# A change to a kernel

A Trainium2 kernel in Tile. Each change is traced through the code before it is run; then its result is given, and at the end why.

## The inputs

From the reference program:

~~~python
D_MODEL = 1024
BATCH = 1
SEQ = 1024
DEPTH = 1
N_META = 16
ATT_HEAD_DIM = 64
ATT_HEADS = D_MODEL // 128
ATT_WIDTH = ATT_HEADS * ATT_HEAD_DIM
Q_BLOCK = 128
SSM_WIDTH = D_MODEL // 2
SSM_GROUP_CH = 16
SSM_GROUPS = SSM_WIDTH // SSM_GROUP_CH
SSM_STATE = 64
DT_MIN = 0.001
DT_MAX = 0.1
IN_COLS = 3 * ATT_WIDTH + SSM_WIDTH + 2 * D_MODEL
MOE_GROUPS = 4
EXPERTS_PER_GROUP = 8
N_EXPERTS = MOE_GROUPS * EXPERTS_PER_GROUP
INNER_TOP_K = 2
EXPERT_FF = D_MODEL // 2
MOE_BLOCK = 128
RMS_EPS = 1e-6
NEG_BIG = -1e30
kernel_name = "hybrid_stickbreak_s5_hmoe_block"
_drawn_inputs = setup_inputs
def setup_inputs(seed: int = 0) -> dict:
    key = jax.random.key(seed)
    ks = jax.random.split(key, 32)
    nrm = jax.random.normal
    f32 = jnp.float32
    D, G, P, C, S = D_MODEL, SSM_GROUPS, SSM_STATE, SSM_GROUP_CH, SSM_WIDTH
    lam_im0 = math.pi * jnp.arange(P, dtype=f32)
    return {
        "x": nrm(ks[0], (BATCH, SEQ, D), f32),
        "meta_tokens": nrm(ks[1], (N_META, D), f32),
        "norm_mix_g": 1.0 + 0.01 * nrm(ks[2], (DEPTH, D), f32),
        "w_in": nrm(ks[3], (DEPTH, D, IN_COLS), f32) * D ** -0.5,
        "ssm_lambda_re": -0.5 + 0.01 * nrm(ks[4], (DEPTH, G, P), f32),
        "ssm_lambda_im": lam_im0 + 0.01 * nrm(ks[5], (DEPTH, G, P), f32),
        "ssm_log_dt": jax.random.uniform(ks[6], (DEPTH, G), f32, math.log(DT_MIN), math.log(DT_MAX)),
        "ssm_b_re": nrm(ks[7], (DEPTH, G, P, C), f32) * (2 * C) ** -0.5,
        "ssm_b_im": nrm(ks[8], (DEPTH, G, P, C), f32) * (2 * C) ** -0.5,
        "ssm_c_re": nrm(ks[9], (DEPTH, G, C, P), f32) * P ** -0.5,
        "ssm_c_im": nrm(ks[10], (DEPTH, G, C, P), f32) * P ** -0.5,
        "ssm_d": nrm(ks[11], (DEPTH, S), f32),
        "ssm_glu_w": nrm(ks[12], (DEPTH, S, S), f32) * S ** -0.5,
        "ssm_glu_b": 0.01 * nrm(ks[13], (DEPTH, S), f32),
        "w_branch_attn": nrm(ks[14], (DEPTH, ATT_WIDTH, D), f32) * ATT_WIDTH ** -0.5,
        "w_branch_ssm": nrm(ks[15], (DEPTH, S, D), f32) * S ** -0.5,
        "w_out": nrm(ks[16], (DEPTH, D, D), f32) * D ** -0.5,
        "norm_ffn_g": 1.0 + 0.01 * nrm(ks[17], (DEPTH, D), f32),
        "router_group_w": nrm(ks[18], (DEPTH, D, MOE_GROUPS), f32) * D ** -0.5,
        "router_group_b": 0.01 * nrm(ks[19], (DEPTH, MOE_GROUPS), f32),
        "router_expert_w": nrm(ks[20], (DEPTH, D, N_EXPERTS), f32) * D ** -0.5,
        "router_expert_b": 0.01 * nrm(ks[21], (DEPTH, N_EXPERTS), f32),
        "expert_w1": nrm(ks[22], (DEPTH, N_EXPERTS, D, EXPERT_FF), f32) * D ** -0.5,
        "expert_w3": nrm(ks[23], (DEPTH, N_EXPERTS, D, EXPERT_FF), f32) * D ** -0.5,
        "expert_w2": nrm(ks[24], (DEPTH, N_EXPERTS, EXPERT_FF, D), f32) * EXPERT_FF ** -0.5,
        "norm_final_g": 1.0 + 0.01 * nrm(ks[25], (D,), f32),
    }
def setup_inputs(seed=0):
    import zlib
    import numpy as np
    out = dict(_drawn_inputs(seed))
    spreads = {}
    factors = {'meta_tokens': 4.266,
     'norm_mix_g': 3.888,
     'ssm_lambda_re': 8.0,
     'ssm_glu_b': 7.956,
     'norm_ffn_g': 2.861,
     'router_group_b': 3.491,
     'router_expert_b': 4.307,
     'norm_final_g': 5.606}
    for name, (base, spread) in spreads.items():
        noise = np.random.default_rng([zlib.crc32(name.encode()), seed]).standard_normal(out[name].shape)
        drawn = base * np.exp(spread * noise) if base else spread * noise
        out[name] = jnp.asarray(drawn.astype(out[name].dtype))
    for name, factor in factors.items():
        out[name] = (out[name] * factor).astype(out[name].dtype)
    return out
~~~

## The kernel

This version passes the check below. Parts that the changes do not touch are left out, as marked.

~~~python
import math
from itertools import chain, islice
from contextlib import ExitStack
import numpy as np
import concourse.bass as bass
import concourse.tile as tile
from concourse import mybir
from concourse._compat import with_exitstack
from concourse.masks import make_identity
F32 = mybir.dt.float32
F32R = mybir.dt.float32r
BF = mybir.dt.bfloat16
I32 = mybir.dt.int32
AF = mybir.ActivationFunctionType
OP = mybir.AluOpType
PSUM = bass.MemoryType.PSUM
DRAM = bass.MemoryType.DRAM
D = 1024
S = 1024
NM = 16
L = S + NM
NT = S // 128
KD = D // 128
HD = 64
G = 32
CH = 16
T = 8
NCH = L // T
NE = 32
FF = 512
EPS = 1e-6
BIG = 1.0e30
RN = 12582912.0
OOB = 1 << 24
SSM_STEPS = 24
MR = 6
CH3 = ((0, 352), (352, 696), (696, 1040))
CHV = ((0, 272), (272, 656), (656, 1040))
CH2 = ((NM, NM + 512), (NM + 512, L))
def _f(ap):
    return ap.bitcast(F32)
def weave(main, fill, n_main, n_fill):
    done = 0
    for k in range(n_main):
        next(main, None)
        while done * n_main < (k + 1) * n_fill:
            next(fill, None)
            done += 1
def drain(*gens):
    for g in gens:
        for _ in g:
            pass
@with_exitstack
def tile_block(ctx, tc, i, out):
    nc = tc.nc
    V, A, P = nc.vector, nc.scalar, nc.gpsimd
    def pool(c, name, bufs=1, side=None, **kw):
        return c.enter_context(tc.tile_pool(name=name, bufs=bufs, side=side, reuse_waits="tile", **kw))
    def bcast(src, n):
        return bass.AP(tensor=src.tensor, offset=src.offset, ap=[[0, 128], [1, n]])
    con = pool(ctx, "con")
    dr = pool(ctx, "dr", space=DRAM)
    ident = con.tile([128, 128], F32, name="ident")
    make_identity(nc, ident)
    u_d = dr.tile([512, T, NCH], F32, name="u_d")
    y_d = dr.tile([512, T, 128], F32, name="y_d")
    attn_d = dr.tile([512, S], F32, name="attn_d")
    gate_d = dr.tile([2 * D, S], F32, name="gate_d")
    h2_d = dr.tile([S, D], F32, name="h2_d")
    hn_d = dr.tile([S, D], F32, name="hn_d")
    tab_d = dr.tile([1024, NE * 4], I32, name="tab_d")
    ye_d = dr.tile([2 * S, D], F32, name="ye_d")
    def split(h, l, src, heng=None, leng=None):
        (A if heng is None else heng).copy(h, src)
        (V if leng is None else leng).tensor_sub(l, src, _f(h))
    def rstd(p, r, ss, part=None):
        n, w = ss.shape
        a = p.tile([128, w], F32, name=f"rs_a{w}")[:n]
        b = p.tile([128, w], F32, name=f"rs_b{w}")[:n]
        t = p.tile([128, w], I32, name=f"rs_t{w}")[:n]
# ... lines 81 to 88 left out
    def scale(other, dst, x, r, g):
        if other:
            A.activation(dst, x, AF.Copy, scale=r)
            P.tensor_mul(dst, dst, g)
        else:
            V.scalar_tensor_tensor(dst, x, r, g, op0=OP.mult, op1=OP.mult)
    def mm3(ps, wh, wl, xh, xl, first, last):
        nc.tensor.matmul(ps, lhsT=wh, rhs=xh, start=first, stop=False)
        nc.tensor.matmul(ps, lhsT=wh, rhs=xl, start=False, stop=False)
        nc.tensor.matmul(ps, lhsT=wl, rhs=xh, start=False, stop=last)
    with ExitStack() as ca:
# ... lines 100 to 102 left out
        def load_w(srcs, pl=wp, bufs=2):
            r = wp.tile([128, 8, 128], F32, name="wr", bufs=2)
            k0 = 0
            for s in srcs:
                n = s.shape[1]
                nc.sync.dma_start(r[:, k0:k0 + n, :], s)
                k0 += n
            h = pl.tile([128, 8, 128], F32R, name="wh", bufs=bufs)
            l = pl.tile([128, 8, 128], F32R, name="wl", bufs=bufs)
            split(h[:, :k0], l[:, :k0], r[:, :k0])
            return h, l
        win = i["w_in"].rearrange("(k p) c -> p k c", p=128)
        gb = con.tile([128, 4], F32, name="glb")
        ei = con.tile([128, 128], I32, name="ei")
        with ExitStack() as cx:
            xp = pool(cx, "xp", side="right")
            xh = xp.tile([128, KD, L], F32R, name="xh")
            xl = xp.tile([128, KD, L], F32R, name="xl")
            gp = pool(cx, "gp", bufs=2, side="right")
            def proj(col, chunks, evac):
                h, l = load_w([win[:, :, col:col + 128]])
                for n0, n1 in chunks:
                    t = ps.tile([128, 512], F32, name="mm", bufs=2)
                    for k in range(KD):
                        mm3(t[:, :n1 - n0], h[:, k, :], l[:, k, :], xh[:, k, n0:n1], xl[:, k, n0:n1], k == 0, k == KD - 1)
                    evac(t, n0, n1)
                    yield
            def gates(ms):
                for m in ms:
                    def ev_g(t, n0, n1):
                        gt = gp.tile([128, 512], F32, name="gt")
                        A.activation(gt, t, AF.Sigmoid)
                        nc.sync.dma_start(gate_d[m * 128:m * 128 + 128, n0 - NM:n1 - NM], gt)
                    yield from proj(2048 + m * 128, CH2, ev_g)
            gen = gates(range(16))
            with ExitStack() as c2:
                par = pool(c2, "par")
                with ExitStack() as c1:
                    p = pool(c1, "n1", bufs=2)
                    g = p.tile([128, D], F32, name="g", bufs=1)
                    def norms(lu, mark):
                        ss = p.tile([128, NT + 1], F32, name="ss", bufs=1)
                        r = p.tile([128, NT + 1], F32, name="rr", bufs=1)
                        V.memset(ss, 1.0)
                        for t0, t1 in ((0, 2), (2, 5), (5, 9)):
                            xs = {}
                            for t in range(t0, t1):
                                n = 128 if t else NM
                                x = xs[t] = p.tile([128, D], F32, name="x", bufs=6)
# ... lines 152 to 154 left out
                                sq = p.tile([128, D], BF, name="sq", bufs=1)
# ... lines 156 to 158 left out
                            for t in range(t0, t1):
                                n, c0 = (128, NM + (t - 1) * 128) if t else (NM, 0)
                                xn = p.tile([128, D], F32, name="xn", bufs=2)
                                scale(t % 3, xn[:n], xs[t][:n], r[:n, t:t + 1], g[:n])
                                for hf in range(2):
                                    tp = ps.tile([128, 4, 128], F32, name="tr", bufs=3)
# ... lines 165 to 172 left out
                    def load_u():
                        for b in range(4):
                            U.append(load_w([win[:, :, 1536 + b * 128:1664 + b * 128]], p, UB))
                            ut.append(p.tile([128, T, NCH], F32, name="ut", bufs=4))
                            yield
                    def ssm_in():
                        for n0, n1 in CHV:
                            for b in range(4):
                                t = ps.tile([128, 512], F32, name="mm", bufs=2)
                                for k in range(KD):
                                    mm3(t[:, :n1 - n0], U[b][0][:, k, :], U[b][1][:, k, :], xh[:, k, n0:n1], xl[:, k, n0:n1],
                                        k == 0, k == KD - 1)
                                A.copy(ut[b][:, :, n0 // T:n1 // T], t[:, :n1 - n0].rearrange("p (c t) -> p t c", t=T))
                                if n1 == L:
                                    nc.sync.dma_start(u_d[b * 128:b * 128 + 128], ut[b])
                                yield
                    prep, U, ut, mark = {}, [], [], []
                    UB, PRE = 4, 0
# ... lines 191 to 220 left out
        with ExitStack() as c4:
            c5 = ExitStack()
            p = pool(c5, "br", side="right")
            ah, al, sh, sl = (p.tile([128, 4, S], F32R, name=n) for n in ("ah", "al", "sh", "sl"))
            with ExitStack() as c6:
# ... lines 226 to 228 left out
                def loads():
                    for k in range(3):
                        for q in range(2):
                            a = at.tile([128, 512], F32, name="y", bufs=2)
                            c = slice(q * 512, q * 512 + 512)
                            nc.sync.dma_start(a, attn_d[k * 128:k * 128 + 128, c])
                            split(ah[:, k, c], al[:, k, c], a)
                            yield
# ... lines 237 to 241 left out
            M = [[[mp.tile([128, 4, 512], F32R, name=n, bufs=b) for _ in range(2)]
# ... lines 243 to 245 left out
            W = [None, None]
            def load_wo(hf):
                W[hf] = [[wop[hf].tile([128, 4, 512], F32R, name="w", bufs=4) for _ in range(2)] for _ in range(2)]
                for q in range(4):
                    h, l = W[hf][q // 2]
                    r = wp.tile([128, 2, 512], F32, name="wr", bufs=2)
                    nc.sync.dma_start(r, wo[:, 2 * q:2 * q + 2, hf * 512:hf * 512 + 512])
                    split(h[:, q % 2 * 2:q % 2 * 2 + 2], l[:, q % 2 * 2:q % 2 * 2 + 2], r)
                    yield
# ... lines 255 to 258 left out
            for m in range(KD):
                h, l = load_w([wb[:, :, m * 128:m * 128 + 128], wa[:, :, m * 128:m * 128 + 128]])
                T2 = []
                for q in range(2):
                    c = slice(q * 512, q * 512 + 512)
                    t = ps.tile([128, 512], F32, name="qk", bufs=2)
# ... lines 265 to 267 left out
                for q in range(2):
                    c = slice(q * 512, q * 512 + 512)
                    ga = p.tile([128, 512], F32, name="ga")
                    gb = p.tile([128, 512], F32, name="gb")
# ... lines 272 to 274 left out
                    t = ps.tile([128, 512], F32, name="mm", bufs=2)
# ... lines 276 to 290 left out
def ssm_prep(tc, p, i, bcast, out):
    nc = tc.nc
    V, A, P = nc.vector, nc.scalar, nc.gpsimd
    def W(name, shape=(128, G), dt=F32, bufs=1):
        return p.tile(list(shape), dt, name=name, bufs=bufs)
# ... lines 296 to 303 left out
    def rnd(o, x, scale):
        V.tensor_scalar(o, x, scale, RN, op0=OP.mult, op1=OP.add)
        V.tensor_scalar(o, o, -RN, None, op0=OP.add)
# ... lines 307 to 408 left out
    def b16(t):
        return t[:, :, None].to_broadcast([128, G, CH])
# ... lines 411 to 420 left out
def ssm(tc, p, ps, ident, u_d, y_d, prep):
    nc = tc.nc
    V, A, P = nc.vector, nc.scalar, nc.gpsimd
    c, s, Lr, Li, d8, BA, BB, C1, C2, sg, nsg, dd = (
        prep[n] for n in ("c", "s", "Lr", "Li", "d8", "BA", "BB", "C1", "C2", "sg", "nsg", "dd"))
    def W(name, shape=(128, G), dt=F32, bufs=1):
        return p.tile(list(shape), dt, name=name, bufs=bufs)
    N = NCH - 1
    for blk in range(4):
        gs = slice(8 * blk, 8 * blk + 8)
        def bj(t, n):
            return t[:, gs, None, :].to_broadcast([128, 8, n, CH])
        def lj(t, n, rev=False):
            v = t[:, 0:n, gs]
            if rev:
                v = v[:, ::-1, :]
            return v.rearrange("p j g -> p g j")[:, :, :, None].to_broadcast([128, 8, n, CH])
        yield
        RC, RS = W("RC", (128, 8, N), bufs=2), W("RS", (128, 8, N), bufs=2)
# ... lines 440 to 465 left out
        E = W("E", (128, 8, 128), bufs=2)
        for g0 in (0, 4):
            tp = ps.tile([128, 4, 128], F32, name="tr", bufs=3)
# ... lines 469 to 471 left out
        KP = W("KP", (CH, 8, 2, 128))
        P.memset(KP[:, :, 0], 0.0)
        for g0 in (0, 4):
            tp = ps.tile([128, 4, 128], F32, name="tr", bufs=3)
# ... lines 476 to 482 left out
        M = W("M", (128, 8, 128), bufs=2)
# ... lines 484 to 487 left out
        U = W("U", (128, 8, NCH), bufs=2)
# ... lines 489 to 493 left out
        for g0, g1 in ((0, 3), (3, 6), (6, 8)):
            bp = ps.tile([128, 3, N], F32, name="qk", bufs=2)
# ... lines 496 to 511 left out
        Y = W("Y", (128, 8, 128), bufs=1)
        for h in range(2):
            yp = ps.tile([128, 512], F32, name="qk", bufs=2).rearrange("p (a b) -> p a b", a=4)
# ... lines 515 to 528 left out
def glu(tc, p, ps, i, load_w, mm3, split, gb, y_d, sh, sl):
    nc = tc.nc
    V, A, P = nc.vector, nc.scalar, nc.gpsimd
    yh = p.tile([128, 4, S], F32R, name="yh", bufs=1)
    yl = p.tile([128, 4, S], F32R, name="yl", bufs=1)
    yd = y_d.rearrange("f t c -> f (t c)")
    def load(k, q):
        y = p.tile([128, 512], F32, name="y", bufs=2)
        nc.sync.dma_start(y, yd[k * 128:k * 128 + 128, q * 512:q * 512 + 512])
        return y
# ... lines 539 to 544 left out
    for m in range(4):
        h, l = load_w([wg[:, :, m * 128:m * 128 + 128]])
        for q in range(2):
            y = load(m, q)
            t = ps.tile([128, 512], F32, name="mm", bufs=2)
# ... lines 550 to 552 left out
            sg = p.tile([128, 512], F32, name="sg", bufs=1)
# ... lines 554 to 558 left out
def att_proj(tc, p, pq, ps, proj, ident, hp, st):
    nc = tc.nc
    V, A, P = nc.vector, nc.scalar, nc.gpsimd
    if True:
        qs = [pq.tile([128, S], F32R, name="qs", bufs=2) for _ in range(2)]
        k1 = [pq.tile([128, L], F32R, name="kh", bufs=2) for _ in range(2)]
        k2 = [pq.tile([128, L], F32R, name="kl", bufs=2) for _ in range(2)]
        def ev_q(t, n0, n1):
            n, m = n1 - n0, n0 - NM
            for e in range(2):
                a, b = slice(64 * e, 64 * e + 64), slice(64 - 64 * e, 128 - 64 * e)
                A.copy(qs[e][a, m:m + n], t[a, :n])
                V.tensor_sub(qs[e][b, m:m + n], t[a, :n], _f(qs[e][a, m:m + n]))
        def ev_k(t, n0, n1):
            n = n1 - n0
            for e in range(2):
                a, b = slice(64 * e, 64 * e + 64), slice(64 - 64 * e, 128 - 64 * e)
                A.copy(k1[e][a, n0:n1], t[a, :n])
                A.copy(k1[e][b, n0:n1], t[a, :n])
                V.tensor_sub(k2[e][a, n0:n1], t[a, :n], _f(k1[e][a, n0:n1]))
                V.tensor_sub(k2[e][b, n0:n1], t[a, :n], _f(k1[e][a, n0:n1]))
        Vt = pq.tile([128, 9, 2, 2, HD], F32R, name="V", bufs=1)
        def ev_v(t, n0, n1):
            vf = p.tile([128, 384], F32, name="vf")
            A.copy(vf[:, :n1 - n0], t[:, :n1 - n0])
            tp = ps.tile([128, 4, 2, HD], F32, name="tr", bufs=3)
# ... lines 585 to 599 left out
def att_pair(tc, p, ps, ident, hp, st, attn_d, ah=None, al=None):
    nc = tc.nc
    V, A, P = nc.vector, nc.scalar, nc.gpsimd
    qs, k1, k2, Vt = st[hp]
    if True:
        for e in range(2):
            for j in range(4):
                wts = []
                for qi in (2 * j, 2 * j + 1):
                    W = NM + 128 * (qi + 1)
                    be = p.tile([128, L], F32, name="be", bufs=4)
                    pr = p.tile([128, L], F32, name="pr", bufs=2)
                    nch = (W + 511) // 512
                    step = -(-W // nch // 8) * 8
                    for c0 in range(0, W, step):
                        c1 = min(W, c0 + step)
                        z = ps.tile([128, 512], F32, name="qk", bufs=2)
                        q = qs[e][:, qi * 128:qi * 128 + 128]
                        nc.tensor.matmul(z[:, :c1 - c0], lhsT=q, rhs=k1[e][:, c0:c1], start=True, stop=False)
                        nc.tensor.matmul(z[:, :c1 - c0], lhsT=q, rhs=k2[e][:, c0:c1], start=False, stop=True)
                        A.activation(be[:, c0:c1], z[:, :c1 - c0], AF.Sigmoid, scale=HD ** -0.5)
                    P.affine_select(out=be[:, W - 128:W], in_=be[:, W - 128:W], pattern=[[-1, 128]], base=0,
                                    channel_multiplier=1, compare_op=OP.is_gt, fill=0.0)
                    V.tensor_scalar(pr[:, :W], be[:, :W], -1.0, 1.0, op0=OP.mult, op1=OP.add)
                    rv = pr[:, :W][:, ::-1]
                    V.tensor_tensor_scan(rv, rv, rv, 1.0, op0=OP.mult, op1=OP.bypass)
                    P.tensor_mul(be[:, :W - 1], be[:, :W - 1], pr[:, 1:W])
                    wts.append(be)
                po = ps.tile([128, 512], F32, name="pv", bufs=1)[:, :256]
                q1 = 2 * j + 1
                items = [(8, 2)] + [(kt, 2) for kt in range(q1)] + [(q1, 1)]
                for b0 in range(0, len(items), 2):
                    blk = items[b0:b0 + 2]
                    tp = ps.tile([128, 2, 2, 128], F32, name="tr", bufs=3)
                    wh = p.tile([128, 2, 2, 128], F32R, name="wth", bufs=3)
                    wl = p.tile([128, 2, 2, 128], F32R, name="wtl", bufs=3)
                    for s, (kt, nq) in enumerate(blk):
                        n = 128 if kt < 8 else NM
                        c0 = NM + kt * 128 if kt < 8 else 0
                        for q in range(2 - nq, 2):
                            nc.tensor.transpose(tp[:n, s, q], wts[q][:, c0:c0 + n], ident)
                    reg = [(128 if kt < 8 else NM, s, 2 - nq) for s, (kt, nq) in enumerate(blk)]
                    if len(reg) == 2 and reg[0][0] == 128 and reg[1][2] == 0:
                        reg = [(128, slice(0, 2), slice(0, 2))]
                    else:
                        reg = [(n, slice(s, s + 1), slice(a, 2)) for n, s, a in reg]
                    for n, s, q in reg:
                        A.copy(wh[:n, s, q], tp[:n, s, q])
                        V.tensor_sub(wl[:n, s, q], tp[:n, s, q], _f(wh[:n, s, q]))
                    for s, (kt, nq) in enumerate(blk):
                        n = 128 if kt < 8 else NM
                        for r, t in enumerate((wh, wl)):
                            nc.tensor.matmul(po[:, (2 - nq) * 128:256], lhsT=Vt[:n, kt, e].rearrange("p a b -> p (a b)"),
                                             rhs=t[:n, s, 2 - nq:2].rearrange("p a b -> p (a b)"),
                                             start=(b0 + s == 0 and r == 0), stop=(b0 + s == len(items) - 1 and r == 1),
                                             skip_group_check=True)
                c = slice(j * 256, j * 256 + 256)
                if ah is None:
                    ao = p.tile([64, 256], F32, name="ao")
                    A.copy(ao, po[64:128, :])
                    V.tensor_add(ao, po[0:64, :], ao)
                    nc.sync.dma_start(attn_d[(2 * hp + e) * 64:(2 * hp + e) * 64 + 64, c], ao)
                else:
                    r, o = slice(64 * e, 64 * e + 64), slice(64 - 64 * e, 128 - 64 * e)
                    ao = p.tile([128, 256], F32, name="ao2", bufs=1)
                    A.copy(ao[o], po[64:128, :])
                    V.tensor_add(ao[o], po[0:64, :], ao[o])
                    A.copy(ah[r, hp, c], ao[o])
                    V.tensor_sub(al[r, hp, c], ao[o], _f(ah[r, hp, c]))
                yield
def out_proj(tc, c4, pool, ps, i, ident, M, W, h2_d, hn_d, tab_d, rstd, scale, split, bcast, con):
    nc = tc.nc
    V, A, P = nc.vector, nc.scalar, nc.gpsimd
    p = pool(c4, "op", bufs=2)
    tri = con.tile([128, 128], BF, name="tri")
    ones = con.tile([128, 128], BF, name="ones")
    V.memset(ones, 1.0)
    P.affine_select(out=tri, in_=ones, pattern=[[1, 128]], base=0, channel_multiplier=-1, compare_op=OP.is_gt, fill=0.0)
    ie = con.tile([128, NE], F32, name="ie")
    P.iota(ie, pattern=[[1, NE]], base=-64, channel_multiplier=0, allow_small_or_imprecise_dtypes=True)
    eg = con.tile([128, 4, 8], F32, name="eg")
    P.iota(eg, pattern=[[1, 4], [0, 8]], base=-64, channel_multiplier=0, allow_small_or_imprecise_dtypes=True)
    tokf = con.tile([128, NT], F32, name="tokf")
    P.iota(tokf, pattern=[[128, NT]], base=0, channel_multiplier=1, allow_small_or_imprecise_dtypes=True)
    pay = con.tile([128, NT, 2, 4], I32, name="pay")
    P.iota(pay, pattern=[[128, NT], [0, 2], [0, 4]], base=0, channel_multiplier=1)
    rb = con.tile([128, 36], F32, name="rb")
    nc.scalar.dma_start(rb, bcast(i["router_b"], 36))
    rw = con.tile([128, KD, 36], F32, name="rw")
    nc.scalar.dma_start(rw, i["router_w"].rearrange("(k p) c -> p k c", p=128))
    gc = con.tile([128, KD], F32, name="gc")
    nc.scalar.dma_start(gc, i["norm_ffn_gc"])
    V.tensor_mul(rw, rw, gc[:, :, None].to_broadcast([128, KD, 36]))
    g2 = p.tile([128, D], F32, name="g2", bufs=1)
    nc.scalar.dma_start(g2, bcast(i["norm_ffn_g"], D))
    OH = con.tile([128, NT, NE], BF, name="OH")
    puts = []
    for t in range(NT):
        ts = slice(t * 128, t * 128 + 128)
        h2 = p.tile([128, D], F32, name="h2")
        nc.sync.dma_start(h2, i["x"][ts, :])
        c = slice(t % 4 * 128, t % 4 * 128 + 128)
        ss = p.tile([128, 2], F32, name="ss")
        r = p.tile([128, 1], F32, name="rs_r")
        sq = p.tile([128, D], F32, name="hn")
        lp = ps.tile([128, 512], F32, name="pv", bufs=1)
        for hf in range(2):
            cs = slice(hf * 512, hf * 512 + 512)
            o = ps.tile([128, 512], F32, name="mm", bufs=2)
            for k in range(KD):
                h, l = (x[:, k % 4] for x in W[hf][k // 4])
                mh, ml = (x[:, k % 4, c] for x in M[t // 4][k // 4])
                nc.tensor.matmul(o, lhsT=mh, rhs=h, start=(k == 0), stop=False)
                nc.tensor.matmul(o, lhsT=mh, rhs=l, start=False, stop=False)
                nc.tensor.matmul(o, lhsT=ml, rhs=h, start=False, stop=(k == KD - 1))
            V.tensor_add(h2[:, cs], h2[:, cs], o)
            A.activation(sq[:, cs], h2[:, cs], AF.Square, accum_out=ss[:, hf:hf + 1])
            tp = ps.tile([128, 4, 128], F32, name="tr", bufs=3)
            for k in range(4):
                nc.tensor.transpose(tp[:, k], h2[:, (hf * 4 + k) * 128:(hf * 4 + k) * 128 + 128], ident)
            hT = p.tile([128, 4, 128], F32, name="hT", bufs=2)
            A.copy(hT, tp)
            for k in range(4):
                nc.tensor.matmul(lp[:, :36], lhsT=hT[:, k], rhs=rw[:, hf * 4 + k], start=(hf + k == 0), stop=(hf * k == 3))
            if hf == 0:
                V.tensor_scalar(ss[:, 0:1], ss[:, 0:1], 1.0 / D, EPS, op0=OP.mult, op1=OP.add)
        rstd(p, r, ss[:, 1:2], ss[:, 0:1])
        hold = route(nc, tc, p, ps, t, lp, r, rb, ie, eg, tri, ones, OH, tokf, pay, tab_d, puts)
        nc.sync.dma_start(h2_d[ts, :], h2)
        scale(1, sq, h2, r, g2)
        nc.sync.dma_start(hn_d[ts, :], sq)
    tab = con.tile([128, NE, 4], I32, name="tab")
    got = nc.sync.dma_start(tab, tab_d[0:128].rearrange("p (e w) -> p e w", w=4))
    lp = ps.tile([128, 512], F32, name="qk", bufs=2)
    for t in range(NT):
        nc.tensor.matmul(lp[:, :NE], lhsT=ones, rhs=OH[:, t], start=(t == 0), stop=(t == NT - 1))
    ov = con.tile([128, NE], F32, name="ov")
    cum = con.tile([128, NE], F32, name="cum")
    one = con.tile([128, NE], F32, name="one")
    nov = con.tile([128, 1], I32, name="nov")
    V.memset(one, 1.0)
    V.tensor_scalar(ov, lp[:, :NE], 1.0 / 128, -1.0 / 128 - 127.0 / 256, op0=OP.mult, op1=OP.add)
    V.tensor_scalar(ov, ov, RN, None, op0=OP.add)
    V.tensor_scalar(ov, ov, -RN, 0.0, op0=OP.add, op1=OP.max)
    V.tensor_tensor_scan(cum, one, ov, 0.0, op0=OP.mult, op1=OP.add)
    tk = con.tile([128, NE], F32, name="tk")
    with tc.issue_after(V.tensor_copy(tk, tab[:, :, 0]).ins):
        V.tensor_copy(nov, cum[:, NE - 1:NE])
    return dict(tab=tab, ov=ov, cum=cum, nov=nov, tk=tk, hold=hold, got=got.ins)
def route(nc, tc, p, ps, t, lp, r, rb, ie, eg, tri, ones, OH, tokf, pay, tab_d, puts):
    V, A, P = nc.vector, nc.scalar, nc.gpsimd
    X = mybir.AxisListType.X
    def w(name, n, dt=F32):
        return p.tile([128, n], dt, name=name)
    lg = w("lg", 36)
    V.scalar_tensor_tensor(lg, lp[:, :36], r, rb, op0=OP.mult, op1=OP.add)
    gl, el = lg[:, 0:4], lg[:, 4:36]
    mx, c = w("mx", 4), w("c_", 4)
    cd, em, oh1, oh2, pf = w("cd", NE), w("em", NE), w("oh1", NE), w("oh2", NE), w("pf", NE)
    def first_max(vals, n, m, c):
        V.tensor_reduce(m, vals, axis=X, op=OP.max)
        V.scalar_tensor_tensor(cd[:, :n], vals, m, ie[:, :n], op0=OP.is_equal, op1=OP.mult)
        V.tensor_reduce(c, cd[:, :n], axis=X, op=OP.min)
    first_max(gl, 4, mx[:, 0:1], c[:, 0:1])
    V.tensor_scalar(em, eg.rearrange("p a b -> p (a b)"), c[:, 0:1], -BIG, op0=OP.not_equal, op1=OP.mult)
    V.tensor_add(em, em, el)
    first_max(em, NE, mx[:, 1:2], c[:, 1:2])
    V.tensor_scalar(oh1, ie, c[:, 1:2], None, op0=OP.is_equal)
    V.scalar_tensor_tensor(em, oh1, -4 * BIG, em, op0=OP.mult, op1=OP.add)
    first_max(em, NE, mx[:, 2:3], c[:, 2:3])
    V.tensor_scalar(oh2, ie, c[:, 2:3], None, op0=OP.is_equal)
    V.tensor_add(OH[:, t], oh1, oh2)
    rp = ps.tile([128, 512], F32, name="qk", bufs=2)
    for s in range(t):
        nc.tensor.matmul(rp[:, :NE], lhsT=ones, rhs=OH[:, s], start=(s == 0), stop=False)
    nc.tensor.matmul(rp[:, :NE], lhsT=tri, rhs=OH[:, t], start=(t == 0), stop=True)
    V.tensor_scalar(c[:, 3:4], c[:, 1:2], c[:, 2:3], float(S), op0=OP.is_gt, op1=OP.mult)
    V.tensor_scalar(pay[:, t, 0, 1:2], c[:, 3:4], tokf[:, t:t + 1], None, op0=OP.add)
    V.tensor_scalar(c[:, 3:4], c[:, 3:4], -1.0, float(S), op0=OP.mult, op1=OP.add)
    V.tensor_scalar(pay[:, t, 1, 1:2], c[:, 3:4], tokf[:, t:t + 1], None, op0=OP.add)
    dl, sa, sb = w("dl", 5), w("sa", 5), w("sb", 5)
    V.tensor_scalar(dl[:, :4], gl, mx[:, 0:1], None, op0=OP.subtract)
    V.tensor_sub(dl[:, 4:5], mx[:, 2:3], mx[:, 1:2])
    A.activation(sa, dl, AF.Sigmoid)
    A.activation(sb, dl, AF.Sigmoid, scale=-1.0)
    V.reciprocal(dl[:, :4], sb[:, :4])
    V.tensor_mul(dl[:, :4], dl[:, :4], sa[:, :4])
    V.tensor_reduce(mx[:, 3:4], dl[:, :4], axis=X, op=OP.add)
    V.reciprocal(mx[:, 3:4], mx[:, 3:4])
    V.tensor_mul(_f(pay[:, t, 0, 2:3]), sb[:, 4:5], mx[:, 3:4])
    V.tensor_mul(_f(pay[:, t, 1, 2:3]), sa[:, 4:5], mx[:, 3:4])
    V.scalar_tensor_tensor(pf, rp[:, :NE], float(NE), ie, op0=OP.mult, op1=OP.add)
    df, di = w("df", 2), w("di", 2, I32)
    for k, oh in enumerate((oh1, oh2)):
        V.scalar_tensor_tensor(cd, pf, 64.0, oh, op0=OP.add, op1=OP.mult, accum_out=df[:, k:k + 1])
    hold = V.tensor_copy(di, df).ins
    rows = tab_d.rearrange("s (e w) -> (s e) w", w=4)
    for k in range(2):
        put = P.indirect_dma_start(out=rows, out_offset=bass.IndirectOffsetOnAxis(ap=di[:, k:k + 1], axis=0), in_=pay[:, t, k],
                                   in_offset=None)
        for other in puts:
            tc.declare_no_dep(put.ins, other, reason="every token and expert has a row of its own")
        puts.append(put.ins)
    return hold
def moe(tc, ctx, pool, i, ident, rt, hn_d, ye_d, tab_d, h2_d, rstd, split, bcast, con, out, rp, mp, wop, scale):
    nc = tc.nc
    V, A, P = nc.vector, nc.scalar, nc.gpsimd
    tab = rt["tab"]
    IO = bass.IndirectOffsetOnAxis
    hs = None
    XG, LU = 3, 3
    PN, PM = (4,), 40
    INIT, RING, HELD, FS = 12, 6, 3, 0
    LAST = 2
    with ExitStack() as c:
        ps = pool(c, "psb", space=PSUM)
        p = pool(c, "ex", bufs=2)
        xg = [p.tile([128, D], F32, name=f"xg{b}", bufs=1) for b in range(XG)]
        P.memset(xg[0], 0.0)
        w13 = [i[w].rearrange("e (k p) f -> e p k f", p=128) for w in ("w1", "w3")]
        w2 = i["w2"].rearrange("e (k p) f -> e p k f", p=128)
        src = []
        num = {}
        def add(key, ap, shape):
            num[key] = len(src)
            src.append((ap, shape))
        for e in range(NE + 1):
            for u in range(2):
                for j, w in enumerate(w13):
                    if e < NE:
                        add((e, u, j), w[e, :, u * 4:u * 4 + 4, :], [128, 4, FF])
            for u in range(2):
                if e:
                    add((e - 1, u, 2), w2[e - 1, :, u * 2:u * 2 + 2, :], [128, 2, D])
        raws, units = {}, {}
        def load(n):
            if n < len(src) and n not in raws:
                k = n if n < INIT else (n - INIT) % RING
                pl, nm, b = (mp, "ms", 2) if 12 <= n < INIT else (rp, "r", 6) if k < 6 else (mp, "m", MR)
                raws[n] = view(_f(pl.tile([128, 4, FF], F32R, name=nm, bufs=b)), src[n][1])
                nc.sync.dma_start(raws[n], src[n][0])
        def view(t, shape):
            return t.rearrange("p a b -> p (a b)").rearrange("p (a b) -> p a b", a=shape[1])
        def page(pl, nm, b, shape):
            return view(_f(pl.tile([128, 4, FF], F32R, name=nm, bufs=b)), shape)
        def unit(n):
            if n not in units:
                load(n)
                pl, nm, b = (mp, "ms", 2) if FS <= n < 6 * NE - LU and n % 3 == 2 else (wop, "w", 4)
                h, l = units[n] = [view(pl.tile([128, 4, FF], F32R, name=nm, bufs=b), src[n][1]) for _ in range(2)]
                split(h, l, raws[n], leng=P if n % 6 in PN and n < PM else V)
            return units[n]
        def gather(e):
            if e >= NE - LAST:
                V.memset(xg[e % XG], 0.0)
            P.indirect_dma_start(out=xg[e % XG], out_offset=None, in_=hn_d, in_offset=IO(ap=tab[:, e, 0:1], axis=0),
                                 bounds_check=S - 1, oob_is_err=False)
        for n in range(INIT):
            load(n)
        with tc.issue_after(rt["hold"]):
            for n in range(HELD):
                unit(n)
        gather(0)
        nov = nc.values_load(rt["nov"][0:1, 0:1], min_val=0, max_val=15)
        it = more_blocks(tc, c, pool, p, ps, i, ident, rt, nov, hn_d, ye_d, tab_d)
        for n in range(1, XG):
            V.tensor_scalar(xg[n], it.to_broadcast([128, D]), 0.0, None, op0=OP.mult)
            gather(n)
        for n in range(INIT, INIT + HELD):
            load(n)
        def xt(e):
            x = xg[e % XG]
            xh = p.tile([128, KD, 128], F32R, name="xh")
            xl = p.tile([128, KD, 128], F32R, name="xl")
            for q in range(2):
                tp = ps.tile([128, 4, 128], F32, name="tr", bufs=2)
                for k in range(4):
                    nc.tensor.transpose(tp[:, k], x[:, (q * 4 + k) * 128:(q * 4 + k) * 128 + 128], ident)
                split(xh[:, q * 4:q * 4 + 4], xl[:, q * 4:q * 4 + 4], tp)
            return xh, xl
        def up(e, xh, xl):
            a = [ps.tile([128, 512], F32, name=n, bufs=2) for n in ("a1", "a3")]
            for u in range(2):
                for w in range(2):
                    h, l = unit(num[e, u, w])
                    for k in range(4):
                        kk = u * 4 + k
                        nc.tensor.matmul(a[w], lhsT=xh[:, kk], rhs=h[:, k], start=(kk == 0), stop=False)
                        nc.tensor.matmul(a[w], lhsT=xh[:, kk], rhs=l[:, k], start=False, stop=False)
                        nc.tensor.matmul(a[w], lhsT=xl[:, kk], rhs=h[:, k], start=False, stop=(kk == KD - 1))
                yield
            s = p.tile([128, FF], F32, name="s")
            A.activation(s, a[0], AF.Sigmoid)
            V.tensor_mul(s, s, a[0])
            V.tensor_mul(s, s, a[1])
            act[e] = s
        def ht(e):
            hh = p.tile([128, 4, 128], F32R, name="hh")
            hl = p.tile([128, 4, 128], F32R, name="hl")
            tp = ps.tile([128, 4, 128], F32, name="tr", bufs=2)
            for k in range(4):
                nc.tensor.transpose(tp[:, k], act[e][:, k * 128:k * 128 + 128], ident)
            split(hh, hl, tp)
            return hh, hl
        def down(e, hh, hl):
            o = [ps.tile([128, 512], F32, name=f"o{n}", bufs=1) for n in range(2)]
            for u in range(2):
                h, l = unit(num[e, u, 2])
                for n in range(2):
                    cs = slice(n * 512, n * 512 + 512)
                    for k in range(2):
                        kk = u * 2 + k
                        nc.tensor.matmul(o[n], lhsT=hh[:, kk], rhs=h[:, k, cs], start=(kk == 0), stop=False)
                        nc.tensor.matmul(o[n], lhsT=hh[:, kk], rhs=l[:, k, cs], start=False, stop=False)
                        nc.tensor.matmul(o[n], lhsT=hl[:, kk], rhs=h[:, k, cs], start=False, stop=(kk == 3))
            gate = _f(tab[:, e, 2:3])
            if e >= NE - LAST:
                t = view(mp.tile([128, 4, FF], F32R, name="ms", bufs=2), [128, 2, D])
                yh, yl = last[e] = t[:, 0], t[:, 1]
                for n in range(2):
                    cs = slice(n * 512, n * 512 + 512)
                    A.activation(yh[:, cs], o[n], AF.Copy, scale=gate)
                    V.scalar_tensor_tensor(yl[:, cs], o[n], gate, _f(yh[:, cs]), op0=OP.mult, op1=OP.subtract)
                return
            y = p.tile([128, D], F32, name="y", bufs=3)
            for n in range(2):
                A.activation(y[:, n * 512:n * 512 + 512], o[n], AF.Copy, scale=gate)
            scatter(e, y)
        def scatter(e, y):
            put = P.indirect_dma_start(out=ye_d, out_offset=IO(ap=tab[:, e, 1:2], axis=0), in_=y, in_offset=None,
                                       bounds_check=2 * S - 1, oob_is_err=False)
            for other in puts:
                tc.declare_no_dep(put.ins, other, reason="every token and expert has a row of its own")
            puts.append(put.ins)
        puts = []
        last = {}
        act, X, H = {}, {0: xt(0)}, {}
        for e in range(NE + 1):
            if e < NE:
                g = up(e, *X[e])
                next(g)
            if e:
                H[e - 1] = ht(e - 1)
            if e < NE:
                drain(g)
            if e + XG < NE:
                gather(e + XG)
            if e + 1 < NE:
                X[e + 1] = xt(e + 1)
            if e:
                down(e - 1, *H[e - 1])
            if e == 4:
                y = p.tile([128, D], F32, name="y", bufs=3)
                V.memset(y, 0.0)
                for n in range(NE - LAST, NE):
                    scatter(n, y)
        at = page(wop, "w", 4, [128, 2, D])
        P.iota(at[:, 0], pattern=[[1, S]], base=0, channel_multiplier=0, allow_small_or_imprecise_dtypes=True)
        hot = view(wop.tile([128, 4, FF], F32R, name="w", bufs=4), [128, 2, S])
        for n in range(LAST):
            V.tensor_scalar(hot[:, n], at[:, 0], rt["tk"][:, NE - LAST + n:NE - LAST + n + 1], None, op0=OP.is_equal)
        g = at[:, 1]
        nc.sync.dma_start(g, bcast(i["norm_final_g"], D))
        two = "(a p) d -> p a d"
        hs = []
        for t in range(0, NT, 2):
            h = page(mp, "m", MR, [128, 2, D])
            nc.sync.dma_start(h, h2_d[t * 128:t * 128 + 256, :].rearrange(two, p=128))
            hs.append(h)
        acc = {}
        for t in range(NT):
            h = hs[t // 2][:, t % 2]
            for n in range(2):
                cs = slice(n * 512, n * 512 + 512)
                o = ps.tile([128, 512], F32, name=("a1", "a3")[n], bufs=2)
                for e in range(LAST):
                    for k, y in enumerate(last[NE - LAST + e]):
                        nc.tensor.matmul(o, lhsT=hot[:, e, t * 128:t * 128 + 128], rhs=y[:, cs], start=(e + k == 0),
                                         stop=(e == LAST - 1 and k == 1))
                V.tensor_add(h[:, cs], h[:, cs], o)
        for t0 in range(0, NT, 2):
            ss = p.tile([128, 2], F32, name="ss")
            r = p.tile([128, 2], F32, name="rr")
            b = []
            for n in range(2):
                b.append(page(*((wop, "w", 4) if n and t0 % 4 else (rp, "r", 6)), [128, 2, D]))
                nc.sync.dma_start(b[n], ye_d[n * S + t0 * 128:n * S + t0 * 128 + 256, :].rearrange(two, p=128))
            for t in range(2):
                h = hs[t0 // 2][:, t]
                V.tensor_add(h, h, b[0][:, t])
                (V if t else P).tensor_add(h, h, b[1][:, t])
                sq = p.tile([128, D], F32, name="y", bufs=3)
                A.activation(sq, h, AF.Square, accum_out=ss[:, t:t + 1])
            rstd(p, r, ss)
            for t in range(2):
                h = hs[t0 // 2][:, t]
                scale(t, h, h, r[:, t:t + 1], g)
                nc.sync.dma_start(out[(t0 + t) * 128:(t0 + t) * 128 + 128, :], h)
def more_blocks(tc, c, pool, pe, ps, i, ident, rt, nov, hn_d, ye_d, tab_d):
    nc = tc.nc
    V, A, P = nc.vector, nc.scalar, nc.gpsimd
    IO = bass.IndirectOffsetOnAxis
    with ExitStack() as c:
        p = pool(c, "ov")
        it = pe.tile([128, 1], F32, name="it", bufs=1)
        V.memset(it, 0.0)
        pid = p.tile([128, 1], F32, name="pid")
        P.iota(pid, pattern=[[0, 1]], base=0, channel_multiplier=1, allow_small_or_imprecise_dtypes=True)
        row = p.tile([128, 8], F32, name="row")
        P.iota(row, pattern=[[128, 8]], base=0, channel_multiplier=1, allow_small_or_imprecise_dtypes=True)
        with tc.For_i(0, nov, 1):
            cm, cn = p.tile([128, NE], F32, name="cm"), p.tile([128, NE], F32, name="cn")
            sc, si = p.tile([128, 24], F32, name="sc"), p.tile([128, 24], I32, name="si")
# ... lines 1013 to 1026 left out
            te = p.tile([128, 4], I32, name="te")
            P.indirect_dma_start(out=te, out_offset=None, in_=tab_d.rearrange("s (e w) -> (s e) w", w=4),
                                 in_offset=IO(ap=si[:, 2:3], axis=0))
            x = pe.tile([128, D], F32, name="y", bufs=3)
# ... lines 1031 to 1033 left out
            xT = _f(pe.tile([128, KD, 128], F32R, name="xh"))
            for q in range(2):
                tp = ps.tile([128, 4, 128], F32, name="tr", bufs=2)
# ... lines 1037 to 1039 left out
            o1, o3 = ps.tile([128, FF], F32, name="a1", bufs=2), ps.tile([128, FF], F32, name="a3", bufs=2)
            for k in range(KD):
                for o, w in ((o1, "w1"), (o3, "w3")):
                    a = pe.tile([128, FF], F32, name="s")
# ... lines 1044 to 1046 left out
            s = p.tile([128, FF], F32, name="s")
# ... lines 1048 to 1050 left out
            tp = ps.tile([128, 4, 128], F32, name="tr", bufs=2)
            for k in range(4):
                nc.tensor.transpose(tp[:, k], s[:, k * 128:k * 128 + 128], ident)
            hT = p.tile([128, 4, 128], F32, name="hT")
            V.tensor_copy(hT, tp)
            y = pe.tile([128, D], F32, name="y", bufs=3)
            o = [ps.tile([128, 512], F32, name=f"o{n}", bufs=1) for n in range(2)]
            for k in range(4):
                a = _f(pe.tile([128, KD, 128], F32R, name="xl")).rearrange("p a b -> p (a b)")
# ... lines 1060 to 1069 left out
    def cat(a, b, ax=0):
        return np.concatenate([a, b], axis=ax)
# ... lines 1072 to 1098 left out
def kernel(**inputs):
# ... lines 1100 to 1103 left out
    for name, a in _layout(inputs).items():
        a = np.ascontiguousarray(a)
        arrays[f"in_{name}_dram"] = a
        aps[name] = nc.dram_tensor(f"in_{name}_dram", a.shape, mybir.dt.from_np(a.dtype), kind="ExternalInput").ap()
    o = nc.dram_tensor("out_0_dram", (1, S, D), F32, kind="ExternalOutput").ap()
# ... lines 1109 to 1113 left out
~~~

## The check

Each version is built for the chip and then run in the instruction-level simulator with its race detector on. The run must end, and the outputs must be finite and agree with the reference within bounds. A version can fail by a data race, a semaphore race, a deadlock, NaN or inf, wrong values, a read of memory that it has not written, or a refusal by the build. The simulator fills memory that was never written with NaN and refuses most reads of bytes that still belong to an earlier tile. Tile gives a tile its slot at its first write; tiles of one tag take their slots in the order in which the code first writes them, while other ready work may be reordered; a deadlock over slots is found when the kernel is built.

## Change 1, to the kernel above

~~~diff
--- before.py
+++ after.py
@@ -807,9 +807,9 @@
     tab = rt["tab"]
     IO = bass.IndirectOffsetOnAxis
     hs = None
-    XG, LU = 3, 3
+    XG, LU = 3, 0
     PN, PM = (4,), 40
-    INIT, RING, HELD, FS = 12, 6, 3, 0
+    INIT, RING, HELD, FS = 12, 7, 3, 0
     LAST = 2
     with ExitStack() as c:
         ps = pool(c, "psb", space=PSUM)
~~~

### Trace

1. The diff, hunk by hunk.
- `LU` 3 → 0: changes the pool chosen in `unit(n)` for n with `n % 3 == 2` in 189..191; tags "ms" (mp, 2 slots) and "w" (wop, 4 slots).
- `RING` 6 → 7: changes `k` in `load(n)`, hence whether raw n ≥ 12 goes to "r" (rp, 6 slots) or "m" (mp, MR = 6 slots). No shape, `bufs` or PSUM tag changes.

2. Numbering of `src`. Expert 0's up units are 0..3. For e = 1..31, up units of e are 6e−2..6e+1, then the down units of e−1 are 6e+2, 6e+3. For e = 31: up 184..187, down(30) 188, 189. Down(31) is 190, 191, and the total is 192 = 6·NE. `unit` is called in rising n: up(e) is drained before down(e−1).

3. `LU`. The condition is now `0 <= n < 192 and n % 3 == 2`. Of 189, 190, 191 only 191 has remainder 2 (191 = 3·63 + 2). So unit 191, `num[31, 1, 2]`, moves from "w" to "ms" and takes two tiles, h and l.

4. Who holds "ms" at the end? The tag has `bufs=2`, in `unit` and in `t = view(mp.tile([128, 4, FF], F32R, name="ms", bufs=2), ...)`. With LAST = 2, that line runs for e = 30 and 31. In write order:
- unit 185: h, l; both slots; released after up(31)'s matmuls.
- unit 188: h, l; both slots; released after down(30)'s u = 0 matmuls.
- unit 189 in "w"; then `last[30]` = t takes one "ms" slot, written by `A.activation(yh[:, cs], o[n], ...)`.
- down(31): unit 190 in "w"; unit 191 now wants two "ms" slots.
- `last[31]` wants one more.

5. When is `last[30]` released? Its last readers are the closing matmuls, `for k, y in enumerate(last[NE - LAST + e])` with `rhs=y[:, cs]`, for every t of 0..7. Each group on `o` runs e = 0 then e = 1, so it reads both `last[30]` and `last[31]`. The slot is freed only after t = 7, n = 1, which follows groups that need `last[31]`.

6. Unit 191 by hand. `split(h, l, raws[191])`: `A.copy(h, src)` takes the free slot. `tensor_sub(l, src, _f(h))` needs a second slot at its first write. Slot holders: `last[30]` and h. Is either freed without l? h is read by that same `tensor_sub` and by down(31)'s matmuls, whose group includes `rhs=l[:, k, cs]`; it cannot go first. `last[30]` waits on the closing matmuls, which wait on `last[31]`, which is written from `o[n]` of down(31), which needs l. The cycle is closed: l → down(31) → `last[31]` → closing matmuls → release of `last[30]` → l. Could l be written before `last[30]`? Tiles of one tag are first written in code order, and `last[30]` comes first. With LU = 3, unit 191 sat in "w" and "ms" held just `last[30]` and `last[31]`, two tiles in two slots.

7. Is "ms" the same tag in both lines? Same pool `mp`, same name, same shape and `bufs=2`. The earlier use of `mp` for `M` (its tag names partly left out) passes `bufs` per name and ends before; it adds no slot to the two declared here.

8. `RING`. For n < 12, k = n: 0..5 in "r", 6..11 in "m". For n ≥ 12, k = (n − 12) % 7: n = 12..17 give k = 0..5, "r"; n = 18 gives k = 6, "m"; 19..24 "r"; 25 "m". Last: n = 191, 179 % 7 = 4, "r". The branch `12 <= n < INIT` stays empty. Before, every n ≥ 12 went to "r".

9. Does a raw in "m" block or get blocked? Raws 6..11 are freed by their `split`. Raw 18 is freed by unit 18's split, and so on; each has only the two readers in `split`. The highest such n is 18 + 7·24 = 186, split in up(31). The four `hs` pages, `page(mp, "m", MR, ...)`, are written after it in code order and need four of six slots, all free once 186 is split. In "r", `load(12..14)` reuse the slots of raws 0..2, split under HELD = 3, as before. Tile size and slot counts are equal, so space is unchanged. Each raw is filled by its `dma_start` before `split` reads it. This hunk closes.

10. Weighing. The `RING` hunk lengthens the prefetch of the raws. The `LU` hunk asks for three live "ms" tiles (`last[30]`, h and l of unit 191) in two slots, with the release of the first dependent on the third. This holds on every schedule. A deadlock over slots is found when the kernel is built, so nothing is simulated and no other fault is met earlier. The forecast is a deadlock reported at build.

Verdict before the run: it deadlocks (chance of passing: 3 in 100).

### Result

The version deadlocked.

~~~text
DeadlockException: Deadlock detected!
Tile ms_13385 (needed by I-13387, InstTensorTensor from kernel.py::75) is waiting for a slot of tag 'ms' (without tag= or offset=, a tile's tag is its name) of pool 'mp' (bufs=2); all of that tag's slots are held by ms_13348, ms_13384.
Tile r_13622 (needed by I-13623, InstDMACopy from kernel.py::986) is waiting for a slot of tag 'r' (without tag= or offset=, a tile's tag is its name) of pool 'raw' (bufs=6); all of that tag's slots are held by r_13382, r_13517, r_13519, r_13552, r_13587, r_13589.
Tile a1_13443 (needed by I-13444, InstMatmult from kernel.py::977) is waiting for a slot of tag 'a1' (without tag= or offset=, a tile's tag is its name) of pool 'psb' (bufs=2); all of that tag's slots are held by a1_13419, a1_13431.
Tile a3_13449 (needed by I-13450, InstMatmult from kernel.py::977) is waiting for a slot of tag 'a3' (without tag= or offset=, a tile's tag is its name) of pool 'psb' (bufs=2); all of that tag's slots are held by a3_13425, a3_13437.
If the tiles on a line above must be live at the same time, raise bufs= for their tag or give some of them another tag.
  line 1109, in kernel: with tile.TileContext(nc, schedule_with_timeline_sim=True) as tc:
~~~

## Trying a fix

Step 6 found this fault: ms_13385 is l of unit 191, and holders ms_13348 and ms_13384 are `last[30]` and h. The r, a1 and a3 lines follow from it. A repair must move `last` out of "ms"; "m" has room, so `LU = 0` stays.

~~~diff
--- before.py
+++ after.py
@@ -915,5 +915,5 @@
             gate = _f(tab[:, e, 2:3])
             if e >= NE - LAST:
-                t = view(mp.tile([128, 4, FF], F32R, name="ms", bufs=2), [128, 2, D])
+                t = view(mp.tile([128, 4, FF], F32R, name="m", bufs=MR), [128, 2, D])
                 yh, yl = last[e] = t[:, 0], t[:, 1]
                 for n in range(2):
~~~

Unit 191 then shares "ms" with earlier units, whose slots free after their matmuls. In "m", raw 186 is split before `last[30]` is needed; two `last` tiles and four `hs` pages fill exactly six slots, with no later tile. Shape, dtype and total space stay equal. The tight count is the new risk, and a fault from `RING = 7` could have been hidden, but the write order shows no cycle, so a pass is likely. Chance of passing: 88 in 100.

The patched version passed the check.

The run confirms that "m" can hold the two `last` tiles and that both changed lines, `LU = 0` and `RING = 7`, can stay; the patched version was not run on a chip. The patch cures the fault. The word "must" in the try is too strong: keeping unit 191 out of "ms", as `LU = 3` did, or a third "ms" slot would also open this cycle, though room for a third slot is not shown. The patch adds an order: the `hs` pages, once free to load after raw 186, now follow the first write of `last[31]` in "m".

## Why change 1 failed

The rule comes from the code and the message: a tag has only `bufs` slots, and a tile keeps its slot until its last access is done. A tile whose release depends on a later tile of its own tag therefore needs a second slot for that one. Before the change, `LU = 3` ended the units in "ms" at 188, so the two slots were left to `last[30]` and `last[31]`.

On a chip. The build stops while the instructions are being ordered, so no program exists and nothing reaches a chip.

The trace in hindsight. Step 6 decided it, by closing the cycle through `last[31]`; steps 4 and 5 gave it the holders and the lifetime of `last[30]`. The pass of the patched version, with `RING` at 7, agrees with steps 8 and 9. Step 7 touched left-out lines, the tag names of `M`; the message settles the slot count of "ms". The trace named no second fault, and the run showed none.

To carry over. When a bound that routes tiles to a tag is moved, list the tiles it newly admits and count them, h and l both, against `bufs` together with any long-lived tile of that tag. Check whether the release of that tile depends on the newcomer. If it does and the count exceeds `bufs`, keep the newcomer out, raise `bufs` where space allows, or move the long-lived tile to a tag whose slots are free by then.
